# A change to a kernel

A Trainium2 kernel in Tile. Each change is traced through the code before it is run; then its result is given, and at the end why.

## The inputs

From the reference program:

~~~python
D_MODEL = 1024
BATCH = 1
SEQ = 2048
DEPTH = 2
GRID_W = 64
CHUNK = 128
Q_BLOCK = 128
D_A = D_MODEL // 2
H_A = 8
HD_A = D_A // H_A
D_B = D_MODEL // 2
HEAD_DIM = 64
H_B = D_B // HEAD_DIM
KV_HEADS = 2
Q_PER_KV = H_B // KV_HEADS
D_KV = KV_HEADS * HEAD_DIM
ROPE_AXIS_DIM = HEAD_DIM // 2
ROPE_THETA = 10000.0
EPS = 1e-6
SPLITS = (D_A, D_A, D_A, D_B, D_KV, D_KV, D_B)
D_IN = sum(SPLITS)
D_MIX = D_A + D_B
kernel_name = "hybrid_gmlp_axial_gqa_encoder"
_drawn_inputs = setup_inputs
def setup_inputs(seed: int = 0) -> dict:
    key = jax.random.key(seed)
    ks = jax.random.split(key, 12)
    f32 = jnp.float32
    x = jax.random.normal(ks[0], (BATCH, SEQ, D_MODEL), f32)
    w_in = jax.random.normal(ks[1], (DEPTH, D_MODEL, D_IN), f32) * D_MODEL ** -0.5
    w_out = jax.random.normal(ks[2], (DEPTH, D_MIX, D_MODEL), f32) * D_MIX ** -0.5
    pre_g = 1.0 + 0.05 * jax.random.normal(ks[3], (DEPTH, D_MODEL), f32)
    post_g = 1.0 + 0.05 * jax.random.normal(ks[4], (DEPTH, D_MODEL), f32)
    ln_a_g = 1.0 + 0.05 * jax.random.normal(ks[5], (DEPTH, D_A), f32)
    ln_a_b = 0.02 * jax.random.normal(ks[6], (DEPTH, D_A), f32)
    spatial_w = jax.random.normal(ks[7], (DEPTH, H_A, CHUNK, CHUNK), f32) * CHUNK ** -0.5
    spatial_b = 1.0 + 0.05 * jax.random.normal(ks[8], (DEPTH, H_A, CHUNK), f32)
    q_norm_g = 1.0 + 0.05 * jax.random.normal(ks[9], (DEPTH, HEAD_DIM), f32)
    k_norm_g = 1.0 + 0.05 * jax.random.normal(ks[10], (DEPTH, HEAD_DIM), f32)
    return {"x": x, "w_in": w_in, "w_out": w_out, "pre_g": pre_g, "post_g": post_g,
            "ln_a_g": ln_a_g, "ln_a_b": ln_a_b, "spatial_w": spatial_w, "spatial_b": spatial_b,
            "q_norm_g": q_norm_g, "k_norm_g": k_norm_g}
def setup_inputs(seed=0):
    import zlib
    import numpy as np
    out = dict(_drawn_inputs(seed))
    spreads = {}
    factors = {'ln_a_b': 3.579, 'q_norm_g': 8.0, 'k_norm_g': 8.0}
    for name, (base, spread) in spreads.items():
        noise = np.random.default_rng([zlib.crc32(name.encode()), seed]).standard_normal(out[name].shape)
        drawn = base * np.exp(spread * noise) if base else spread * noise
        out[name] = __import__('jax').numpy.asarray(drawn.astype(out[name].dtype))
    for name, factor in factors.items():
        out[name] = (out[name] * factor).astype(out[name].dtype)
    return out
~~~

## The kernel

This version passes the check below. Parts that the changes do not touch are left out, as marked.

~~~python
from contextlib import ExitStack
import concourse.bass as bass
import concourse.tile as tile
from concourse import bass_utils, mybir
from concourse.bass import ds, ts
from concourse.masks import make_identity
from concourse._compat import with_exitstack
F32 = mybir.dt.float32
F32R = mybir.dt.float32r
F16 = mybir.dt.float16
I32 = mybir.dt.int32
AF = mybir.ActivationFunctionType
ALU = mybir.AluOpType
AX = mybir.AxisListType
PSUM = bass.MemoryType.PSUM
DRAM = bass.MemoryType.DRAM
P = 128
D = 1024
ND = D // P
GRP = 512
TPG = GRP // P
NH = 8
HD = 64
NKV = 2
EPS = 1e-6
WB = 256
C_U, C_VA, C_GA, C_Q, C_K, C_GB = 0, 512, 1024, 1536, 2048, 2304
RSQRT_MAGIC = float(0x5F3759DF)
EXP_SHIFT = 4.1588830833596715
EXP_BITS = 0x7F800000
V_TOP = float(268 << 23)
NORM_SCALE = -8192.0 / D ** 0.5
@with_exitstack
def encoder(ctx: ExitStack, tc, x, w_in, w_out, pre_g, post_g, ln_a_g, ln_a_b,
            spatial_w, spatial_b, q_norm_g, k_norm_g, rope, out):
    nc = tc.nc
    S = x.shape[1]
    DEPTH = w_in.shape[0]
    NT = S // P
    NG = S // GRP
    HN = 2
    HALF = min(2, NG)
    const = ctx.enter_context(tc.tile_pool(name="const", bufs=1))
    big = ctx.enter_context(tc.tile_pool(name="big", bufs=6))
    wp = ctx.enter_context(tc.tile_pool(name="wp", bufs=6))
    fp = ctx.enter_context(tc.tile_pool(name="fp", bufs=10))
    rowp = ctx.enter_context(tc.tile_pool(name="rowp", bufs=5))
    lay = ctx.enter_context(tc.tile_pool(name="lay", bufs=1))
    small = ctx.enter_context(tc.tile_pool(name="small", bufs=2))
    psum = ctx.enter_context(tc.tile_pool(name="psum", bufs=1, space=PSUM))
    dram = ctx.enter_context(tc.tile_pool(name="dram", bufs=1, space=DRAM))
    def big_t(shape, name, dt=F32R):
        return big.tile(shape, dt, name=name, tag="big")
    def w_t(shape, name, dt=F32R):
        return wp.tile(shape, dt, name=name, tag="w")
    def f_t(name, n=GRP, dt=F32):
        return fp.tile([P, n], dt, name=name, tag="f")
    def row_t(name, shape=(P, D), dt=F32):
        return rowp.tile(list(shape), dt, name=name, tag="row")
    def ps_t(name):
        return psum.tile([P, GRP], F32, name=name, tag="ps", bufs=7)
    class Pinned:
        def __init__(self, engine):
            self.engine = engine
        def __getattr__(self, name):
            call = getattr(self.engine, name)
            def f(*args, **kw):
                return tc.keep_in_program_order(call(*args, **kw))
            return f
    PE, ACT, DVE, POOL = Pinned(nc.tensor), Pinned(nc.scalar), Pinned(nc.vector), Pinned(nc.gpsimd)
    ident = const.tile([P, P], F32, name="ident")
    make_identity(nc, ident)
    ones1 = const.tile([1, P], F32, name="ones1")
    nc.vector.memset(ones1, 1.0)
    two = const.tile([P, 32], F32, name="two")
# ... lines 76 to 79 left out
    one_h = const.tile([P, 32], F16, name="one_h")
    nc.vector.memset(one_h, 1.0)
    shift = const.tile([P, 1], F32, name="shift")
    nc.vector.memset(shift, EXP_SHIFT)
    ws_d = dram.tile([P, 2, NH * P], F32, name="ws_d")
    xn_d = [[dram.tile([P, D], F32, name=f"xn_{l}_{t}") for t in range(NT)] for l in range(DEPTH - 1)]
    q_d = [dram.tile([NH, 2, HD, GRP], F16, name=f"q_d{g}") for g in range(NG)]
    m_d = [dram.tile([NH, GRP], F16, name=f"m_d{g}") for g in range(NG)]
    gb_d = [dram.tile([P, TPG, NH * HD], F32, name=f"gb_d{g}") for g in range(NG)]
    y_d = [dram.tile([P, ND, 2, GRP], F32, name=f"y_d{g}") for g in range(NG)]
    h_d = [dram.tile([P, D], F32, name=f"h_d{t}") for t in range(HN * TPG)]
    a_d = [dram.tile([P, D], F32, name=f"a_d{j}") for j in range(TPG)]
    z_d = [dram.tile([P, 4, GRP], F32, name=f"z_d{g}") for g in range(NG)]
    def x_src(l, t):
        return x[0, t * P:(t + 1) * P, :] if l == 0 else xn_d[l - 1][t]
    def x_dst(l, t):
        return out[0, t * P:(t + 1) * P, :] if l == DEPTH - 1 else xn_d[l][t]
    def rsqrt_steps(ms, n, tag, v):
        y = small.tile([P, n], F32, name="rs_y", tag=f"rs_y{tag}")
        t = small.tile([P, n], F32, name="rs_t", tag=f"rs_t{tag}")
        steps = [lambda: v.tensor_scalar(y.bitcast(I32), ms.bitcast(I32), -0.5, RSQRT_MAGIC, ALU.mult, ALU.add)]
        for _ in range(3):
            steps += [lambda: v.tensor_tensor(t, y, y, ALU.mult),
                      lambda: v.scalar_tensor_tensor(t, t, -0.5, ms, ALU.mult, ALU.mult),
                      lambda: v.scalar_tensor_tensor(y, t, 1.5, y, ALU.add, ALU.mult)]
        return y, steps
    def rsqrt_row_steps(ss, z, tag, v):
        m = small.tile([P, 1], F32, name="rs_m", tag=f"rs_m{tag}")
        t = small.tile([P, 1], F32, name="rs_t", tag=f"rs_t{tag}")
        steps = [lambda: v.tensor_scalar(m, ss[:, 0:1], ss[:, 1:2], D * EPS, ALU.add, ALU.add),
                 lambda: v.tensor_scalar(z.bitcast(I32), m.bitcast(I32), -0.5, RSQRT_MAGIC, ALU.mult, ALU.add)]
        for c in (-3.0, -12.0, -768.0):
            steps += [lambda: v.tensor_scalar(t, z, z, m, ALU.mult, ALU.mult),
                      lambda c=c: v.tensor_scalar(z, t, c, z, ALU.add, ALU.mult)]
        return steps
    def rsqrt(ms, n, tag):
        y, steps = rsqrt_steps(ms, n, tag, nc.vector)
        for f in steps:
            f()
        return y
    class Obj:
        pass
    class Background:
        def __init__(self):
            self.now = 0
            self.jobs = []
        def add(self, delay, f):
            self.jobs.append((self.now + delay, f))
            self.jobs.sort(key=lambda j: j[0])
        def tick(self):
            self.now += 1
            for _ in range(2):
                if self.jobs and self.jobs[0][0] <= self.now:
                    self.jobs.pop(0)[1]()
        def flush(self):
            while self.jobs:
                self.jobs.pop(0)[1]()
    sums = psum.tile([P, GRP], F32, name="sums")
    bg = Background()
    PASSES = ((0, 0), (0, 1), (1, 0))
    class Project:
        def __init__(self, l):
            self.l = l
            self.stores = []
        def begin(self):
            self.g_pre = lay.tile([P, ND], F32, name="g_pre", bufs=2)
            raw = self.load_w([C_K])
            nc.sync.dma_start(self.g_pre, pre_g[self.l].rearrange("(t p) -> p t", p=P))
            self.w_kv = self.split_w(raw)
        def gains(self):
            l = self.l
            self.two = lay.tile([P, 32], F32, name="two_v")
            self.gain_q = lay.tile([P, 2, HD], F32, name="gain_q")
            self.gain_k = lay.tile([P, 2, HD], F32, name="gain_k")
# ... lines 154 to 159 left out
            top = small.tile([P, 2, 2], F32, name="g_top")
            e = small.tile([P, 2], F32, name="g_exp")
            inv = small.tile([P, 2], F32, name="g_inv")
            for i, gain in enumerate((self.gain_q, self.gain_k)):
                nc.vector.tensor_reduce(top[:, i, 0:1], gain[:, 0], AX.X, ALU.max)
                nc.vector.tensor_reduce(top[:, i, 1:2], gain[:, 0], AX.X, ALU.min, negate=True)
            nc.vector.tensor_tensor(e, top[:, :, 0], top[:, :, 1], ALU.max)
            ei = e.bitcast(I32)
            nc.vector.tensor_scalar(ei, ei, EXP_BITS, None, ALU.bitwise_and)
            nc.vector.tensor_scalar(ei, ei, float(97 << 23), float(157 << 23), ALU.max, ALU.min)
            nc.vector.tensor_scalar(inv.bitcast(I32), ei, -1.0, float(254 << 23), ALU.mult, ALU.add)
            for i, gain in enumerate((self.gain_q, self.gain_k)):
                nc.vector.tensor_scalar(gain, gain, inv[:, i:i + 1], None, ALU.mult)
            self.unit = lay.tile([P, 1], F32, name="unit", bufs=2)
            nc.vector.tensor_scalar(self.unit, e[:, 0:1], e[:, 1:2], HD ** -0.5, ALU.mult, ALU.mult)
        def spatial_weights(self):
            l = self.l
            self.lng = lay.tile([P, 4], F32, name="lng")
            nc.sync.dma_start(self.lng, ln_a_g[l].rearrange("(t p) -> p t", p=P))
            self.zbias = lay.tile([P, 4, P], F32, name="zbias")
            wsT = row_t("wsT")
            for hf in range(2):
                raw = f_t("fa")
                nc.sync.dma_start(raw.rearrange("p (g j) -> p g j", g=4),
                                  spatial_w[l, 4 * hf:4 * hf + 4].rearrange("g i j -> i g j"))
                hi = f_t("fh", dt=F32R)
                lo = f_t("fl", dt=F32R)
                def t(hf=hf, raw=raw, hi=hi, lo=lo):
                    ps = ps_t("pt")
                    for g in range(4):
                        PE.transpose(ps[:, g * P:(g + 1) * P], raw[:, g * P:(g + 1) * P], ident)
                    sl = slice(hf * GRP, (hf + 1) * GRP)
                    nc.vector.tensor_copy(wsT[:, sl], ps)
                    nc.scalar.copy(hi, wsT[:, sl])
                    nc.gpsimd.tensor_tensor(lo, wsT[:, sl], hi.bitcast(F32), ALU.subtract)
                    nc.sync.dma_start(ws_d[:, 0, sl], hi.bitcast(F32))
                    nc.sync.dma_start(ws_d[:, 1, sl], lo.bitcast(F32))
                bg.add(WS_DELAY + 2 * hf, t)
            lnb = f_t("fb")
            nc.sync.dma_start(lnb, ln_a_b[l].partition_broadcast(P))
            sb = row_t("sb_row", (1, D))
            nc.sync.dma_start(sb, spatial_b[l:l + 1].rearrange("o g i -> o (g i)"))
            for c in range(4):
                def b(c=c):
                    ps = ps_t("pt")
                    PE.matmul(ps[:, 0:2 * P], lnb[:, c * P:(c + 1) * P], wsT[:, 2 * c * P:(2 * c + 2) * P],
                              start=True, stop=False)
                    PE.matmul(ps[:, 0:2 * P], ones1, sb[:, 2 * c * P:(2 * c + 2) * P], start=False, stop=True)
                    nc.vector.tensor_copy(self.zbias[0:HD, c, :], ps[0:HD, 0:P])
                    nc.vector.tensor_copy(self.zbias[HD:P, c, :], ps[HD:P, P:2 * P])
                bg.add(WS_DELAY + 8 + 2 * c, b)
        def load_w(self, cols):
            raw = w_t([P, ND, WB], "w_raw", F32)
            n = WB // len(cols)
            for i, c in enumerate(cols):
                nc.sync.dma_start(raw[:, :, i * n:(i + 1) * n],
                                  w_in[self.l, :, c:c + n].rearrange("(d p) e -> p d e", p=P))
            return raw
        def split_w(self, raw):
            hi = w_t([P, ND, WB], "w_hi")
            lo = w_t([P, ND, WB], "w_lo")
            for d in range(ND):
                g = self.g_pre[:, d:d + 1]
                nc.scalar.activation(hi[:, d], raw[:, d], AF.Copy, scale=g)
                nc.vector.scalar_tensor_tensor(lo[:, d], raw[:, d], g, hi.bitcast(F32)[:, d],
                                               ALU.mult, ALU.subtract)
            return hi, lo
        def hT_jobs(self, g, tail=False):
            hT = [big_t([P, 2, ND // 2, GRP], "hT") for _ in range(2)]
            xs = [None] * TPG
            act, dve = (ACT, DVE) if tail else (nc.scalar, nc.vector)
            def prep(j):
                def f():
                    done = self.l > 0 and g < HN
                    src = h_d[g * TPG + j] if done else x_src(self.l, g * TPG + j)
                    if done:
                        xs[j] = xt = [f_t("x_h") for _ in range(2)]
                        for i in range(2):
                            nc.sync.dma_start(xt[i], src[:, i * GRP:(i + 1) * GRP])
                        return
                    row = row_t("x_t")
                    xs[j] = xt = [row[:, 0:GRP], row[:, GRP:D]]
                    nc.sync.dma_start(row, src)
                    junk = ps_t("sq")
                    parts = small.tile([P, 2], F32, name="ss_x", bufs=4)
                    for i in range(2):
                        nc.scalar.activation(junk, xt[i], AF.Square, accum_out=parts[:, i:i + 1])
                    z = small.tile([P, 1], F32, name="rs_x", bufs=4)
                    for f in rsqrt_row_steps(parts, z, "x", nc.vector):
                        f()
                    for i in range(2):
                        nc.vector.tensor_scalar(xt[i], xt[i], z, 1.0 / NORM_SCALE, ALU.mult, ALU.mult)
                return f
            def trans(j, q):
                def f():
                    ps = ps_t("pt").rearrange("p (d t) -> p d t", d=4)
                    for d in range(4):
                        PE.transpose(ps[:, d, :], xs[j][q][:, d * P:(d + 1) * P], ident)
                    sl = slice(j * P, (j + 1) * P)
                    act.copy(hT[q][:, 0, :, sl], ps)
                    dve.tensor_tensor(hT[q][:, 1, :, sl], ps, hT[q].bitcast(F32)[:, 0, :, sl], ALU.subtract)
                return f
            return hT, [prep(j) for j in range(TPG)], [trans(j, q) for j in range(TPG) for q in range(2)]
        def proj_tok(self, hT, j, w, ps=None, c0=0):
            if ps is None:
                ps = ps_t("pp")
            n = 0
            for a, b in PASSES:
                for d in range(ND):
                    PE.matmul(ps[:, c0:c0 + WB], hT[d // 4][:, a, d % 4, j * P:(j + 1) * P], w[b][:, d, :],
                              start=(n == 0), stop=(n == 3 * ND - 1))
                    n += 1
                bg.tick()
            return ps
        def proj_ch(self, hT, w, c0):
            ps = ps_t("pp")
            n = 0
            for a, b in PASSES:
                for d in range(ND):
                    PE.matmul(ps, w[b][:, d, c0:c0 + P], hT[d // 4][:, a, d % 4, :],
                              start=(n == 0), stop=(n == 3 * ND - 1))
                    n += 1
                    if n % 4 == 0:
                        bg.tick()
            return ps
        def rope_rows(self, g, gain):
            cs = f_t("fa").rearrange("p (t a d) -> p t a d", t=TPG, a=2)
            nc.sync.dma_start(cs.rearrange("p t a d -> p t (a d)"),
                              rope[g * GRP:(g + 1) * GRP, :].rearrange("(t p) e -> p t e", p=P))
            nc.gpsimd.tensor_tensor(cs, cs, gain.unsqueeze(1).broadcast_to([P, TPG, 2, HD]), ALU.mult)
            return cs
        def norm_rope(self, banks, n, tb):
            ms = small.tile([P, len(banks), 2, n], F32, name="ms_q", tag=f"ms_q{n}")
# ... lines 293 to 312 left out
        def banked(self, hT, w):
            banks = []
            for i in range(TPG // 2):
                ps = self.proj_tok(hT, 2 * i, w)
                banks.append(self.proj_tok(hT, 2 * i + 1, w, ps, WB))
            return banks
# ... lines 319 to 329 left out
                    def trans(t=g * TPG + 2 * i + j, j=j, kk=kk):
                        pk = ps_t("pt")
                        for k in range(NKV):
                            PE.transpose(pk[:, k * P:(k + 1) * P], kk[:, NKV * j + k], ident)
                        pk = pk[:, 0:NKV * P].rearrange("p (k s) -> p k s", k=NKV)
                        tt = slice(t * P, (t + 1) * P)
                        nc.scalar.copy(k_st[:, :, tt], pk)
                        nc.vector.tensor_tensor(k_lo[0:HD, :, tt], pk[0:HD], k_st[0:HD, :, tt], ALU.subtract)
# ... lines 338 to 357 left out
        def do_va(self, g, vs, ws):
            mv = small.tile([P, TPG, 2], F32, name="mv_v")
            ms = small.tile([P, TPG], F32, name="ms_v")
            for j, v in enumerate(vs):
                st = small.tile([P, 6], F32, name="st_v")
# ... lines 363 to 366 left out
            for j, vh in enumerate(vs):
                nc.vector.tensor_scalar(vh, vh, mv[:, j, 0:1], rs[:, j:j + 1], ALU.subtract, ALU.mult)
                s = Obj()
                def split(s=s, vh=vh):
                    s.hi = f_t("fh", dt=F32R)
                    s.lo = f_t("fl", dt=F32R)
                    nc.scalar.copy(s.hi, vh)
                    nc.gpsimd.tensor_tensor(s.lo, vh, s.hi.bitcast(F32), ALU.subtract)
                def mix(c, s=s, j=j):
                    if c == 0:
                        s.zt = f_t("fb").rearrange("p (c i) -> p c i", c=4)
                    pz = ps_t("pt")
                    cs, gs = slice(c * P, (c + 1) * P), slice(2 * c * P, (2 * c + 2) * P)
# ... lines 380 to 387 left out
                    if c == 3:
                        nc.sync.dma_start(z_d[g][:, :, j * P:(j + 1) * P], s.zt)
                bg.add(1 + 5 * j, split)
                for c in range(4):
                    bg.add(VA_DELAY + 5 * j + c, lambda c=c, mix=mix: mix(c))
        def do_gate(self, g, c, pg, pu):
            z = f_t("fb")
            nc.sync.dma_start(z, z_d[g][:, c, :])
            th = f_t("fa")
            nc.scalar.activation(th, pg, AF.Tanh, scale=0.5)
            nc.vector.scalar_tensor_tensor(th, th, 1.0, pg, ALU.add, ALU.mult)
            nc.vector.tensor_tensor(th, pu, th, ALU.mult)
            nc.vector.scalar_tensor_tensor(th, th, 0.5, z, ALU.mult, ALU.mult)
            hi = f_t("fh", dt=F32R)
            lo = f_t("fl", dt=F32R)
            nc.scalar.copy(hi, th)
            nc.gpsimd.tensor_tensor(lo, th, hi.bitcast(F32), ALU.subtract)
            nc.sync.dma_start(y_d[g][:, c, 0], hi.bitcast(F32))
            nc.sync.dma_start(y_d[g][:, c, 1], lo.bitcast(F32))
        def do_gb(self, g, banks, b):
            for i, ps in enumerate(banks):
                th = f_t("fa")
                nc.scalar.activation(th, ps, AF.Tanh, scale=0.5)
                nc.vector.scalar_tensor_tensor(th, th, 1.0, ps, ALU.add, ALU.mult)
                nc.sync.dma_start(gb_d[g][:, 2 * i:2 * i + 2, b * WB:(b + 1) * WB],
                                  th.rearrange("p (t e) -> p t e", t=2))
        def scale_v(self):
            v32, v16 = self.kv[2:]
            top = small.tile([P, 2], F32, name="v_top")
            row = small.tile([1, 1], F32, name="v_row")
            e = small.tile([P, 1], F32, name="v_exp")
            nc.vector.tensor_reduce(top[:, 0:1], v32.rearrange("p t k d -> p (t k d)"), AX.X, ALU.max)
            nc.vector.tensor_reduce(top[:, 1:2], v32.rearrange("p t k d -> p (t k d)"), AX.X, ALU.min, negate=True)
            nc.vector.tensor_tensor(top[:, 0:1], top[:, 0:1], top[:, 1:2], ALU.max)
            def spread():
                ps = ps_t("pt")
                PE.transpose(ps[0:1, 0:P], top[:, 0:1], ident)
                nc.vector.tensor_reduce(row, ps[0:1, 0:P], AX.X, ALU.max)
            def spread_row():
                self.top = ps_t("pt")
                PE.matmul(self.top[:, 0:1], ones1, row, start=True, stop=True)
            def scale():
                nc.vector.tensor_copy(e, self.top[:, 0:1])
                ei = e.bitcast(I32)
                nc.vector.tensor_scalar(ei, ei, EXP_BITS, None, ALU.bitwise_and)
                nc.vector.tensor_scalar(ei, ei, float(64 << 23), None, ALU.max)
                nc.vector.tensor_scalar(ei, ei, -1.0, V_TOP, ALU.mult, ALU.add)
                nc.vector.tensor_scalar(self.two, two, e, None, ALU.mult)
            def apply(i):
                def f():
                    t = slice(4 * i, 4 * i + 4)
                    hi = v16[:, t, :, 0:HD]
                    nc.scalar.activation(hi, v32[:, t], AF.Copy, scale=e)
                    nc.vector.scalar_tensor_tensor(v16[:, t, :, HD:2 * HD], v32[:, t], e, hi, ALU.mult, ALU.subtract)
                return f
            bg.add(6, spread)
            bg.add(11, spread_row)
            bg.add(13, scale)
            for i in range(NT // 4):
                bg.add(14 + i, apply(i))
        def run(self, kv, first, last_jobs, first_wo):
            self.kv = kv
            hTs = {0: first}
            halves = [list(range(h, min(h + HALF, NG))) for h in range(0, NG, HALF)]
            w_kv = self.w_kv
            for n, gs in enumerate(halves):
                if len(gs) > 1:
                    hTs[gs[1]], preps, trans = self.hT_jobs(gs[1])
                    late = self.l == 0 and n == 0
                    for j, f in enumerate(preps):
                        if late:
                            bg.add(8 + j, f)
                        else:
                            f()
                    for m, f in enumerate(trans):
                        bg.add((13 if late else T_DELAY) + 3 * m // 2, f)
                if n == 0:
                    self.gains()
                w = self.split_w(self.load_w([C_Q]))
                for i, g in enumerate(gs):
                    if i == 0:
                        for f in self.stores:
                            f()
                        self.stores = []
                    if i == len(gs) - 1:
                        raw = self.load_w([C_Q + WB])
                    self.do_kv(g, self.banked(hTs[g], w_kv))
                    if i == len(gs) - 1:
                        w_next = self.split_w(raw)
                        raw = self.load_w([C_VA])
# ... lines 478 to 486 left out
                raw = self.load_w([C_VA + WB])
                ws = [row_t("ws", dt=F32R) for _ in range(2)]
                for i in range(2):
                    nc.sync.dma_start(ws[i].bitcast(F32), ws_d[:, i])
                w = [w, self.split_w(raw)]
                raw = self.load_w([C_GB])
                for g in gs:
                    vs = []
                    for j in range(TPG):
                        ps = self.proj_tok(hTs[g], j, w[0])
                        self.proj_tok(hTs[g], j, w[1], ps, WB)
                        v = f_t("fv")
                        nc.scalar.copy(v, ps)
                        vs.append(v)
                    self.do_va(g, vs, ws)
                w = self.split_w(raw)
                blocks = [[C_GB + WB]] + [[C_GA + c * P, C_U + c * P] for c in range(4)]
                if n + 1 < len(halves):
                    blocks.append([C_K])
                if n + 1 == len(halves):
                    self.scale_v()
                    last_jobs()
# ... lines 509 to 515 left out
                for c in range(4):
                    raw = self.load_w(blocks.pop(0)) if blocks else None
                    for i, g in enumerate(gs):
                        if i == len(gs) - 1 and c == 3 and n + 1 < len(halves):
                            g2 = halves[n + 1][0]
                            hTs[g2], preps, trans = self.hT_jobs(g2)
                            for j in range(TPG):
                                preps[j]()
                            for m, f in enumerate(trans):
                                bg.add(6 + 2 * m, f)
                        pg = self.proj_ch(hTs[g], w, 0)
                        pu = self.proj_ch(hTs[g], w, P)
                        self.do_gate(g, c, pg, pu)
                        if i == 0 and c == 3 and n + 1 == len(halves):
                            hTs[g] = None
                            first_wo()
                        if i == 0 and raw is not None:
                            w_next = self.split_w(raw)
                    w = w_next
                w_kv = w
                bg.flush()
    KK_DELAY = 20
    Q_DELAY = 16
    PRE = 8
    SHARE_0 = 15
    SHARE = 15
    T_DELAY = 9
    VA_DELAY = 9
    LAG = 3
    LAG_LO = 3
    BATCH = 8
    N_HI = 12
    N_F = 4
    N_LO = 12
    LAST_0 = 5
    LAST_1 = 12
    WS_DELAY = 18
    def attend(l, kv, nxt):
        k_st, k_lo, _, v16 = kv
        wo = [[], []]
        g_post = None
        def wout_steps(cs, act, dve):
            for b in range(2):
                wo[b].append(big_t([P, ND // 2, D], "wo"))
            def step(c, hf):
                def f():
                    if hf == 0:
                        step.raw = row_t("wo_raw")
                        nc.sync.dma_start(step.raw, w_out[l, c * P:(c + 1) * P, :])
                    sl = slice(hf * GRP, (hf + 1) * GRP)
                    hi = wo[0][c // 4][:, c % 4, sl]
                    act.copy(hi, step.raw[:, sl])
                    dve.tensor_tensor(wo[1][c // 4][:, c % 4, sl], step.raw[:, sl], hi.bitcast(F32), ALU.subtract)
                return f
            return [step(c, hf) for c in cs for hf in range(2)]
        units = [(qb, h) for qb in range(NG) for h in range(NH)]
        later = {}
        def at(k, f):
            later.setdefault(k, []).append(f)
        state = [Obj() for _ in units]
        pairs = [Obj() for _ in range(len(units) // 2)]
        def load_qm(u):
            qb, h = units[u]
            s = state[u]
            s.qm = f_t("q_m", dt=F16)
            nc.sync.dma_start(s.qm, q_d[qb][h].rearrange("a d t -> (a d) t"))
            s.mx = small.tile([P, TPG, NG], F32, name="mx", bufs=3)
        def load_q(u):
            qb, h = units[u]
            s = state[u]
            s.qs = f_t("q_st", dt=F16)
            nc.sync.dma_start(s.qs, q_d[qb][h].rearrange("a d t -> (a d) t"))
            s.q2 = f_t("q2", dt=F16)
            nc.sync.dma_start(s.q2[0:HD], q_d[qb][h, 0])
            nc.sync.dma_start(s.q2[HD:HD + 1], m_d[qb][h:h + 1])
        def max_step(u, n, pe, dve):
            s = state[u]
            j, c = n // NG, n % NG
            kv = units[u][1] // (NH // NKV)
            ps = ps_t("pmax")
            pe.matmul(ps, s.qm[:, j * P:(j + 1) * P], k_st[:, kv, c * GRP:(c + 1) * GRP], start=True, stop=True)
            dve.tensor_reduce(s.mx[:, j, c:c + 1], ps, AX.X, ALU.max)
        def max_row(u, dve):
            s = state[u]
            s.m = small.tile([P, TPG], F32, name="m_neg", bufs=3)
            dve.tensor_reduce(s.m, s.mx, AX.X, ALU.max, negate=True)
        def stack_max(u, pe, act):
            s = state[u]
            qb, h = units[u]
            ps = ps_t("t2")
            pe.transpose(ps[0:TPG, 0:P], s.m, ident)
            rows = small.tile([TPG, P], F16, name="m_rows")
            act.copy(rows, ps[0:TPG, 0:P])
            nc.sync.dma_start(m_d[qb][h].rearrange("(t p) -> t p", p=P), rows)
        def finish(u, k):
            qb, h = units[u]
            side = h % 2
            s, pr = state[u], pairs[u // 2]
            r, o = slice(side * HD, (side + 1) * HD), slice((1 - side) * HD, (2 - side) * HD)
            def half():
                if side == 0:
                    pr.o = f_t("o_pair")
                ACT.copy(pr.o[r], s.po[o])
            def whole():
                DVE.tensor_tensor(pr.o[r], s.po[r], pr.o[r], ALU.add)
            def den_t():
                s.ds = f_t("den")
                DVE.transpose(s.ds, sums)
            def den():
                s.pd = ps_t("pd")
                rows = s.ds.rearrange("p (t c j) -> p t c j", c=4, j=32)
                for c in range(4):
                    PE.matmul(s.pd[32 * c:32 * c + 32, 0:TPG], layers[l].two, rows[:, :, c, 0], start=True, stop=True)
            def rden():
                s.rd = small.tile([P, TPG], F32, name="rden")
                DVE.reciprocal(s.rd, s.pd[:, 0:TPG])
            def gate():
                gv = pr.gb[:, :, r]
                DVE.tensor_tensor(gv, gv, s.rd.unsqueeze(2).broadcast_to([P, TPG, HD]), ALU.mult)
            def gate_t():
                pr.pg = ps_t("pg")
                for j in range(TPG):
                    PE.transpose(pr.pg[:, j * P:(j + 1) * P], pr.gb[:, j, :], ident)
            def mul():
                DVE.tensor_tensor(pr.o, pr.pg, pr.o, ALU.mult)
            def split():
                y_hi = f_t("y_hi", dt=F32R)
                y_lo = f_t("y_lo", dt=F32R)
                ACT.copy(y_hi, pr.o)
                (DVE if u + 1 == len(units) else POOL).tensor_tensor(y_lo, pr.o, y_hi.bitcast(F32), ALU.subtract)
                if (qb, h) == units[-1]:
                    last_y.extend([y_hi, y_lo])
                    return
                c = 4 + h // 2
                nc.sync.dma_start(y_d[qb][:, c, 0], y_hi.bitcast(F32))
                nc.sync.dma_start(y_d[qb][:, c, 1], y_lo.bitcast(F32))
            if u + 1 == len(units):
                for n, f in ((0, den_t), (0, den), (1, rden), (1, gate), (1, half), (1, whole), (2, gate_t), (2, mul),
                             (2, split)):
                    at(k + n, f)
                return
            at(k, half)
            at(k, whole)
            at(k, den_t)
            narrow.append(den)
            at(k + BATCH, rden)
            at(k + BATCH + 1, gate)
            if side == 0:
                return
            at(k + BATCH + 3, gate_t)
            at(k + BATCH + 4, mul)
            at(k + BATCH + 5, split)
        narrow = []
        post_queue = []
        last_y = []
        def part_steps():
            seq = []
            for j in range(TPG):
                s = Obj()
                def load(s=s, j=j):
                    s.y = w_t([P, ND, 2, P], "y_t")
                    nc.sync.dma_start(s.y.bitcast(F32)[:, 0:4], y_d[NG - 1][:, 0:4, :, j * P:(j + 1) * P])
                    s.o = row_t("o_t")
                def mm(n, c, a, b, hf, s=s):
                    def f():
                        if n == 0:
                            s.ps = ps_t("pout")
                        PE.matmul(s.ps, s.y[:, c, a, :], wo[b][0][:, c, hf * GRP:(hf + 1) * GRP],
                                  start=(n == 0), stop=(n == 11))
                    return f
                def evac(hf, s=s, j=j):
                    def f():
                        ACT.copy(s.o[:, hf * GRP:(hf + 1) * GRP], s.ps)
                        if hf == 1:
                            nc.sync.dma_start(a_d[j], s.o)
                    return f
# ... lines 692 to 695 left out
                seq.append((load, body))
            order = [seq[0][0]] + [lambda: None] * 12
            for j in range(TPG):
                if j + 1 < TPG:
# ... lines 700 to 702 left out
        def product(s, lhs, c, b, hf, start, stop):
            PE.matmul(s.ps[hf], lhs, wo[b][c // 4][:, c % 4, hf * GRP:(hf + 1) * GRP], start=start, stop=stop)
        def out_steps(qb):
            loads, bodies = [], []
            for j in range(TPG):
                t = qb * TPG + j
                s = Obj()
                s.ps = [None, None]
                def load(s=s, j=j):
                    s.y = w_t([P, ND, 2, P], "y_t")
                    for cs in (slice(0, 4), slice(4, ND)):
                        nc.sync.dma_start(s.y.bitcast(F32)[:, cs], y_d[qb][:, cs, :, j * P:(j + 1) * P])
                def begin(s=s, t=t):
                    s.x = row_t("x_r")
                    nc.sync.dma_start(s.x, x_src(l, t))
                    s.o = row_t("o_t")
                    s.ss = small.tile([P, 2], F32, name="ss_o", bufs=4)
                def mm(n, c, a, b, s, hf):
                    def f():
                        if n == 0:
                            s.ps[hf] = ps_t("pout")
                        product(s, s.y[:, c, a, :], c, b, hf, n == 0, n == 3 * ND - 1)
                    return f
                def evac(s, hf, t):
                    def f():
                        sl = slice(hf * GRP, (hf + 1) * GRP)
                        ACT.activation(s.o[:, sl], s.ps[hf], AF.Square, accum_out=s.ss[:, hf:hf + 1])
                        DVE.tensor_tensor(s.o[:, sl], s.ps[hf], g_post[:, sl], ALU.mult)
                        if hf == 1:
                            post_queue.extend(post_steps(s, t))
                    return f
                body = [begin]
                for hf in range(2):
                    mms = [(c, a, b) for c in range(ND) for a, b in PASSES]
                    body += [mm(n, *m, s, hf) for n, m in enumerate(mms)] + [evac(s, hf, t)]
                loads.append(load)
                bodies.append(body)
            seq = [loads[0], loads[1]]
            for j, body in enumerate(bodies):
                seq += body
                if j + 2 < TPG:
                    seq.append(loads[j + 2])
            return seq
        def last_steps():
            qb = NG - 1
            held = TPG // 2
            tiles = [Obj() for _ in range(TPG)]
            def load_y(i):
                def f():
                    y = w_t([P, ND, 2, P], "y_t").rearrange("p c a t -> p (c a t)")[:, 0:3 * 4 * P]
                    y = y.rearrange("p (c a t) -> p c a t", c=3, a=2)
                    nc.sync.dma_start(y.bitcast(F32), y_d[qb][:, 4:ND - 1, :, i * 2 * P:(i + 1) * 2 * P])
                    for k in range(2):
                        s = tiles[2 * i + k]
                        s.y = y[:, :, :, k * P:(k + 1) * P]
                        s.ps = [None, None]
                return f
            def load_part(i):
                def f():
                    while post_queue:
                        post_queue.pop(0)()
                    for j in (2 * i, 2 * i + 1):
                        tiles[j].o = row_t("o_t")
                        nc.sync.dma_start(tiles[j].o, a_d[j])
                        tiles[j].ss = small.tile([P, 2], F32, name="ss_o", bufs=4)
                return f
            def load_x(i):
                def f():
                    x = w_t([P, 2, D], "x_w", F32)
                    for k in range(2):
                        tiles[2 * i + k].x = x[:, k]
                        nc.sync.dma_start(x[:, k], x_src(l, qb * TPG + 2 * i + k))
                return f
            def mm(s, hf, n, c, a, b, stop):
                def f():
                    if n == 0:
                        s.ps[hf] = ps_t("pout")
                    product(s, s.y[:, c - 4, a, :], c, b, hf, n == 0, stop)
                return f
            def rest(s, j, hf):
                def f():
                    if j >= held:
                        s.ps[hf] = ps_t("pout")
                    for n, (a, b) in enumerate(PASSES):
                        product(s, last_y[a][:, j * P:(j + 1) * P], ND - 1, b, hf, n == 0 and j >= held, n == 2)
                return f
            def add(s, hf):
                def f():
                    o = s.o[:, hf * GRP:(hf + 1) * GRP]
                    DVE.tensor_tensor(o, s.ps[hf], o, ALU.add)
                return f
            def square(s, hf):
                def f():
                    ACT.activation(s.ps[hf], s.o[:, hf * GRP:(hf + 1) * GRP], AF.Square,
                                   accum_out=s.ss[:, hf:hf + 1])
                return f
            def post(i):
                def f():
                    both = [post_steps(tiles[j], qb * TPG + j, last=True) for j in (2 * i, 2 * i + 1)]
                    for pair in zip(*both):
                        post_queue.extend(pair)
                return f
            seq = []
            for j, s in enumerate(tiles):
                for hf in range(2):
                    mms = [(c, a, b) for c in range(4, ND - 1) for a, b in PASSES]
                    seq += [mm(s, hf, n, *m, j >= held and n == 8) for n, m in enumerate(mms)]
                    if j >= held:
                        seq.append(add(s, hf))
# ... lines 812 to 821 left out
        def post_steps(s, t, last=False):
            z = small.tile([P, 1], F32, name="rs_o", bufs=4)
            def gain(i):
                sl = slice(i * WB, (i + 1) * WB)
                return lambda: POOL.tensor_tensor(s.o[:, sl], s.o[:, sl], g_post[:, sl], ALU.mult)
            def add(hf):
                def f():
                    sl = slice(hf * GRP, (hf + 1) * GRP)
                    DVE.scalar_tensor_tensor(s.o[:, sl], s.o[:, sl], z, s.x[:, sl], ALU.mult, ALU.add)
                    if last and nxt is None:
                        nc.sync.dma_start(x_dst(l, t)[:, sl], s.o[:, sl])
                return f
            steps = ([gain(i) for i in range(D // WB)] if last else []) + rsqrt_row_steps(s.ss, z, "o", DVE) + [add(0), add(1)]
            def store():
                nc.sync.dma_start(x_dst(l, t), s.o)
# ... lines 837 to 840 left out
            if nxt is not None and t < HN * TPG:
                ss = small.tile([P, 2], F32, name="ss_o", bufs=4)
                zh = small.tile([P, 1], F32, name="rs_o", bufs=4)
                def square(hf):
                    sl = slice(hf * GRP, (hf + 1) * GRP)
                    return lambda: ACT.activation(s.x[:, sl], s.o[:, sl], AF.Square, accum_out=ss[:, hf:hf + 1])
                def scale(hf):
                    sl = slice(hf * GRP, (hf + 1) * GRP)
                    return lambda: DVE.tensor_scalar(s.x[:, sl], s.o[:, sl], zh, 1.0 / NORM_SCALE,
                                                     ALU.mult, ALU.mult)
                steps += [square(0), square(1)] + rsqrt_row_steps(ss, zh, "o", DVE) + [scale(0), scale(1)]
                steps.append(lambda: nc.sync.dma_start(h_d[t], s.x))
            return steps
        total = len(units) * NT
        fill = []
        fill_to = NH * NT
        pre = min(PRE, len(units) - 2)
        steps = TPG * NG
        span = ((len(units) - 1) * NT - 16) // (len(units) - pre)
        def before():
            n0 = 0
            for u in range(pre):
                bg.add(max(n0 - 10, 0), lambda u=u: load_qm(u))
                for n in range(steps):
                    bg.add(n0 + 4 + n, lambda u=u, n=n: max_step(u, n, PE, nc.vector))
                bg.add(n0 + steps + 6, lambda u=u: max_row(u, nc.vector))
                bg.add(n0 + steps + 8, lambda u=u: stack_max(u, PE, nc.scalar))
                n0 += steps
            bg.add(n0 + 4, lambda: load_q(0))
            bg.add(n0 + 4, lambda: load_qm(pre))
        def first_wo():
            nonlocal g_post
            g_post = row_t("g_post")
            nc.sync.dma_start(g_post, post_g[l].partition_broadcast(P))
            nc.scalar.mul(g_post, g_post, 1.0 / NORM_SCALE)
            for f in wout_steps(range(4), nc.scalar, nc.vector):
                f()
        yield before, first_wo
        both = [w_t([P, 8, GRP], "p_parts", F16) for _ in range(3)]
        both = [b[:, n] for b in both for n in range(8)]
        his, los = both[:N_HI], both[N_HI:]
        fs = w_t([P, N_F, GRP], "p_f", F32)
        def p_hi(k):
            return his[k % N_HI]
        def p_f(k):
            return fs[:, k % N_F]
        def p_lo(k):
            return los[k % N_LO]
        for n, f in enumerate(wout_steps(range(4, ND), ACT, DVE)):
            at(12 + 12 * n, f)
        at(1, lambda: fill.extend(part_steps()))
        for u in range(1, len(units)):
            at(u * NT - 10, lambda u=u: load_q(u))
        for u in range(pre, len(units)):
            k0 = (u - pre) * span
            if k0 >= 8:
                at(k0 - 8, lambda u=u: load_qm(u))
            for n in range(steps):
                at(k0 + n * span // steps, lambda u=u, n=n: max_step(u, n, PE, DVE))
            at(k0 + span + 1, lambda u=u: max_row(u, DVE))
            at(k0 + span + 3, lambda u=u: stack_max(u, PE, ACT))
        def load_gb(u):
            qb, h = units[u]
            pairs[u // 2].gb = f_t("gb").rearrange("p (t e) -> p t e", t=TPG)
            nc.sync.dma_start(pairs[u // 2].gb, gb_d[qb][:, :, (h // 2) * P:(h // 2 + 1) * P])
        def pop_fill(n):
            for _ in range(n):
                if fill and fill[0] is None:
                    if not last_y:
                        return
                    fill.pop(0)
                if fill:
                    fill.pop(0)()
        def weight(k):
            return 2 if k >= total - 2 * NT else 1
        end = total + LAG_LO
        def sub_lo(k, engine):
            engine.tensor_tensor(p_lo(k), p_f(k), p_hi(k), ALU.subtract)
        def dve_share(k):
            n = SHARE_0 if k < NH * NT else SHARE
            return k * n // 100 != (k + 1) * n // 100
        def begin_last():
            nonlocal fill_to
            assert not fill
            fill.extend(last)
            fill_to = end + LAST_1
        load, last = last_steps()
        if nxt is not None:
            at(end + 3, nxt.begin)
        at(total - LAST_0 - 7, load)
        at(total - LAST_0, begin_last)
        for k in range(end + 4):
            if k < total:
                u, i = k // NT, k % NT
                s = state[u]
                kv = units[u][1] // (NH // NKV)
                if i == 0 and units[u][1] % 2 == 0:
                    load_gb(u)
                ss = slice(i * P, (i + 1) * P)
                sp = ps_t("sp")
                PE.matmul(sp, k_st[:, kv, ss], s.qs, start=True, stop=False)
                PE.matmul(sp, k_lo[0:HD + 1, kv, ss], s.q2[0:HD + 1], start=False, stop=True)
                ACT.activation(p_hi(k), sp, AF.Exp, bias=shift, scale=layers[l].unit)
                ACT.activation(p_f(k), sp, AF.Exp, bias=shift, scale=layers[l].unit)
                if not dve_share(k):
                    sub_lo(k, POOL)
            for _ in range(2):
                if post_queue:
                    post_queue.pop(0)()
            kb = k - 1
            if 0 <= kb < total and dve_share(kb):
                sub_lo(kb, DVE)
            for f in later.pop(k, []):
                f()
            if k >= end:
                pop_fill((4, 5, 20)[min(k - end, 2)])
            elif fill:
                room = sum(weight(q) for q in range(k, max(k + 1, fill_to)))
                pop_fill(-(-len(fill) * weight(k) // room))
            kb = k - LAG
            if 0 <= kb < total:
                u, i = kb // NT, kb % NT
                s = state[u]
                kv = units[u][1] // (NH // NKV)
                if i == 0:
                    s.po = ps_t("po")
                PE.matmul(s.po, v16[:, i, kv, :], p_hi(kb), start=(i == 0), stop=False)
            kb = k - LAG_LO
            if 0 <= kb < total:
                u, i = kb // NT, kb % NT
                s = state[u]
                kv = units[u][1] // (NH // NKV)
                if i % BATCH == BATCH - 1:
                    while narrow:
                        narrow.pop(0)()
                    for n in range(i - BATCH + 1, i + 1):
                        kn = kb - i + n
                        q = n % 2 * HD
                        for c in range(0, HD, 32):
                            PE.matmul(s.po[q + c:q + c + 32], v16[:, n, kv, c:c + 32], p_lo(kn),
                                      start=False, stop=(n >= NT - 2))
                        q = HD - q
                        PE.matmul(sums[q:q + 32], one_h, p_lo(kn), start=(n < 2), stop=(n >= NT - 2))
                        PE.matmul(sums[q + 32:q + HD], one_h, p_hi(kn), start=(n < 2), stop=(n >= NT - 2))
                if i == NT - 1:
                    finish(u, k + 1)
                    if units[u][1] == NH - 1 and u + 1 < len(units):
                        fill_to = min(k + 16 + NH * NT, total - LAST_0)
                        at(k + 16, lambda qb=units[u][0]: fill.extend(out_steps(qb)))
        assert not later
        if nxt is not None:
            nxt.first, preps, trans = nxt.hT_jobs(0, True)
            for j in range(TPG):
                bg.add(1 + j, preps[j])
                bg.add(6 + 4 * j, trans[2 * j])
                bg.add(8 + 4 * j, trans[2 * j + 1])
        n = 0
        while fill:
            pop_fill(1)
            n += 1
            if n % 2 == 0:
                bg.tick()
            for _ in range(2):
                if post_queue:
                    post_queue.pop(0)()
        bg.flush()
        while post_queue:
            post_queue.pop(0)()
    layers = [Project(l) for l in range(DEPTH)]
    layers[0].first, preps, trans = layers[0].hT_jobs(0)
    for j in range(TPG):
        preps[j]()
        if j == 0:
# ... lines 1014 to 1019 left out
    for l in range(DEPTH):
        k_t = big_t([P, 2, NKV, S], "k_t", F16)
        kv = [k_t[:, 0], k_t[:, 1]]
        v_t = big_t([P, 2, NT * NKV * HD], "v_st")
        kv.append(v_t.bitcast(F32)[:, 0].rearrange("p (t k d) -> p t k d", t=NT, k=NKV))
        kv.append(v_t.bitcast(F16)[:, 1].rearrange("p (t k d) -> p t k d", t=NT, k=NKV))
        nc.vector.memset(kv[1][HD:HD + 1], 1.0)
        att = attend(l, kv, layers[l + 1] if l + 1 < DEPTH else None)
        layers[l].run(kv, layers[l].first, *next(att))
        for _ in att:
            pass
_INS = ['x', 'w_in', 'w_out', 'pre_g', 'post_g', 'ln_a_g', 'ln_a_b', 'spatial_w', 'spatial_b',
        'q_norm_g', 'k_norm_g']
def _rope_table(seq):
    import numpy as np
    pos = np.arange(seq)
    inv = (np.float32(10000.0) ** (-np.arange(0, 32, 2, dtype=np.float32) / np.float32(32))).astype(np.float32)
    parts = []
    for p in (pos // 64, pos % 64):
        ang = p.astype(np.float32)[:, None] * inv[None, :]
        parts.append((np.cos(ang), np.sin(ang)))
    c = np.concatenate([parts[0][0], parts[0][0], parts[1][0], parts[1][0]], axis=1)
    s = np.concatenate([-parts[0][1], parts[0][1], -parts[1][1], parts[1][1]], axis=1)
    return np.ascontiguousarray(np.concatenate([c, s], axis=1).astype(np.float32))
def kernel(**inputs):
# ... lines 1045 to 1054 left out
    for name, a in given:
        arrays[f"in_{name}_dram"] = a
        args.append(nc.dram_tensor(f"in_{name}_dram", a.shape, _mybir.dt.from_np(a.dtype), kind="ExternalInput").ap())
    args.append(nc.dram_tensor("out_0_dram", shape, _mybir.dt.float32, kind="ExternalOutput").ap())
# ... lines 1059 to 1063 left out
~~~

## The check

Each version is built for the chip and then run in the instruction-level simulator with its race detector on. The run must end, and the outputs must be finite and agree with the reference within bounds. A version can fail by a data race, a semaphore race, a deadlock, NaN or inf, wrong values, a read of memory that it has not written, or a refusal by the build. The simulator fills memory that was never written with NaN and refuses most reads of bytes that still belong to an earlier tile. Tile gives a tile its slot at its first write; tiles of one tag take their slots in the order in which the code first writes them, while other ready work may be reordered; a deadlock over slots is found when the kernel is built.

## Change 1, to the kernel above

~~~diff
--- before.py
+++ after.py
@@ -42,7 +42,7 @@
     HALF = min(2, NG)
     const = ctx.enter_context(tc.tile_pool(name="const", bufs=1))
     big = ctx.enter_context(tc.tile_pool(name="big", bufs=6))
-    wp = ctx.enter_context(tc.tile_pool(name="wp", bufs=6))
+    wp = ctx.enter_context(tc.tile_pool(name="wp", bufs=8))
     fp = ctx.enter_context(tc.tile_pool(name="fp", bufs=10))
     rowp = ctx.enter_context(tc.tile_pool(name="rowp", bufs=5))
     lay = ctx.enter_context(tc.tile_pool(name="lay", bufs=1))
@@ -543,10 +543,10 @@
     VA_DELAY = 9
     LAG = 3
     LAG_LO = 3
-    BATCH = 8
-    N_HI = 12
+    BATCH, BATCH_END = 16, 8
+    N_HI = 20
     N_F = 4
-    N_LO = 12
+    N_LO = 20
     LAST_0 = 5
     LAST_1 = 12
     WS_DELAY = 18
@@ -583,9 +583,9 @@
         def load_q(u):
             qb, h = units[u]
             s = state[u]
-            s.qs = f_t("q_st", dt=F16)
+            q = f_t("q_st", 2 * GRP, F16)
+            s.qs, s.q2 = q[:, 0:GRP], q[:, GRP:2 * GRP]
             nc.sync.dma_start(s.qs, q_d[qb][h].rearrange("a d t -> (a d) t"))
-            s.q2 = f_t("q2", dt=F16)
             nc.sync.dma_start(s.q2[0:HD], q_d[qb][h, 0])
             nc.sync.dma_start(s.q2[HD:HD + 1], m_d[qb][h:h + 1])
         def max_step(u, n, pe, dve):
@@ -658,13 +658,17 @@
             at(k, whole)
             at(k, den_t)
             narrow.append(den)
-            at(k + BATCH, rden)
-            at(k + BATCH + 1, gate)
+            n = batch(u + 1)
+            at(k + n, rden)
+            at(k + n + 1, gate)
             if side == 0:
+                at(k + n - 8, lambda: load_gb(u))
                 return
-            at(k + BATCH + 3, gate_t)
-            at(k + BATCH + 4, mul)
-            at(k + BATCH + 5, split)
+            at(k + n + 3, gate_t)
+            at(k + n + 4, mul)
+            at(k + n + 5, split)
+        def batch(u):
+            return BATCH_END if u >= len(units) - 3 else BATCH
         narrow = []
         post_queue = []
         last_y = []
@@ -876,7 +880,7 @@
             for f in wout_steps(range(4), nc.scalar, nc.vector):
                 f()
         yield before, first_wo
-        both = [w_t([P, 8, GRP], "p_parts", F16) for _ in range(3)]
+        both = [w_t([P, 8, GRP], "p_parts", F16) for _ in range((N_HI + N_LO) // 8)]
         both = [b[:, n] for b in both for n in range(8)]
         his, los = both[:N_HI], both[N_HI:]
         fs = w_t([P, N_F, GRP], "p_f", F32)
@@ -934,8 +938,6 @@
                 u, i = k // NT, k % NT
                 s = state[u]
                 kv = units[u][1] // (NH // NKV)
-                if i == 0 and units[u][1] % 2 == 0:
-                    load_gb(u)
                 ss = slice(i * P, (i + 1) * P)
                 sp = ps_t("sp")
                 PE.matmul(sp, k_st[:, kv, ss], s.qs, start=True, stop=False)
@@ -970,10 +972,11 @@
                 u, i = kb // NT, kb % NT
                 s = state[u]
                 kv = units[u][1] // (NH // NKV)
-                if i % BATCH == BATCH - 1:
+                size = batch(u)
+                if i % size == size - 1:
                     while narrow:
                         narrow.pop(0)()
-                    for n in range(i - BATCH + 1, i + 1):
+                    for n in range(i - size + 1, i + 1):
                         kn = kb - i + n
                         q = n % 2 * HD
                         for c in range(0, HD, 32):
@@ -985,8 +988,8 @@
                 if i == NT - 1:
                     finish(u, k + 1)
                     if units[u][1] == NH - 1 and u + 1 < len(units):
-                        fill_to = min(k + 16 + NH * NT, total - LAST_0)
-                        at(k + 16, lambda qb=units[u][0]: fill.extend(out_steps(qb)))
+                        fill_to = min(k + BATCH + 8 + NH * NT, total - LAST_0)
+                        at(k + BATCH + 8, lambda qb=units[u][0]: fill.extend(out_steps(qb)))
         assert not later
         if nxt is not None:
             nxt.first, preps, trans = nxt.hT_jobs(0, True)
~~~

### Trace

1. Hunks in order.
- `wp` bufs 6→8: tag "w", SBUF.
- `BATCH` 8→16, `BATCH_END` 8, `N_HI` and `N_LO` 12→20: the p_hi and p_lo rings.
- `load_q`: one `[P, 2*GRP]` F16 tile of tag "f" replaces two; `qs` and `q2` are its halves.
- `finish`: delays use `batch(u + 1)`; `load_gb` is queued here; new `batch`.
- `both`: 3→5 tiles of tag "w".
- Main loop: `load_gb` removed.
- Lo and `sums` matmuls (PSUM `po`, `sums`) grouped by `batch(u)`.
- `fill_to` and `out_steps` delay 16→24.

2. Slot sizes, bytes per partition.
- "w": `[P, 8, 256]` fp32 = 8192; y_t 8·2·128·4 = 8192; p_parts 8·512·2 = 8192; p_f 4·512·4 = 8192; x_w 2·1024·4 = 8192. Eight slots are 65536, up from 49152, a growth of 16384.
- "big": hT 2·4·512·4 = 16384; k_t 2·2·2048·2 = 16384; v_st 2·2048·4 = 16384; wo 4·1024·4 = 16384. Six slots: 98304.
- "f": 2048 each. The new q tile is 1024·2 = 2048, so the slot does not grow. Ten slots: 20480.
- "row": 4096 × 5 = 20480.
- Sum before: 98304 + 49152 + 20480 + 20480 = 188416 (184 KiB). Sum after: 204800 (200 KiB).

3. The limit. The Trainium skill, "SBUF — State Buffer", gives 224 KiB active per partition and about 208 KiB usable after 16 KiB of DMA-descriptor scratch. That leaves about 8,000 for `const`, `lay` and `small`. Do they fit? Tile pads SBUF tiles to 32 bytes per partition, and a tile on fewer partitions still takes its bytes on all of them.
- `const`: ident 512, ones1 512, two 128, one_h 64, shift 32 = 1248. Lines 76 to 79 are left out.
- `lay`: g_pre 2·32 = 64, two_v 128, gain_q 512, gain_k 512, unit 64, lng 32, zbias 4·128·4 = 2048; total 3360.
- `small`, printed lines, bufs 2 unless given. g_top, g_exp, g_inv 192. ss_x 128, rs_x 128. rs_m and rs_t for "x" and "o" 256. ss_o 128, rs_o 128. mv_v, ms_v, st_v 192. v_top, v_row, v_exp 192. mx 64·3 = 192, m_neg 96. m_rows 256·2 = 512. rden 64. Subtotal 2208.
- `small`, partly unseen: ms_q for n = 2 or 4 is 32 to 64 bytes × 2 per tag, about 192 in all. Its rsqrt y and t, and those of `do_va`, add about 512.
- Total about 1248 + 3360 + 2208 + 704 = 7520. With step 2: 212320, which is about 500 bytes under about 212,800.
The printed lines fit narrowly. Tiles in the left-out lines of gains, norm_rope, do_kv, do_q and do_va cannot be counted, so a refusal for space is possible but not shown.

4. Slots of tag "w" during attention. Before: 3 parts + `fs` = 4 held, 2 free. After: 5 + 1 = 6 held of 8, again 2 free. `out_steps` keeps at most two y_t alive, since `loads[j + 2]` follows body j. The pressure in `load_y`, `load_x` and `nxt.begin` is no higher than the earlier count. `(20 + 20) // 8 = 5` gives 40 slices: `his` 20, `los` 20. The middle tile holds four of each, in distinct byte ranges.

5. Ring reuse. NT = 16, 32 units, total = 512. `batch(u)` is 16 for u ≤ 28 and 8 for u = 29, 30, 31.
- Unit 0: the group fires at kb = 15, k = 18, and reads kn = 0..15. In trip 18 ACT has already written p_hi(18), slot 18. Slot 0 is next written at k = 20, after the read. The span 0..18 is 19 ≤ 20 slots.
- Unit 10: kb = 175, k = 178, kn = 160..175, slots 0..15. Steps 176..178 sit in slots 16..18, with no overlap.
- p_lo(15) is traced at k = 15 (POOL) or k = 16 (DVE), before 18.
- Units 29 to 31 need only 11 slots.
- `start=(n < 2)` and `stop=(n >= NT - 2)` depend on n only, so the flags are unchanged. p_f with N_F = 4 is read at k or k+1.

6. `sums` reuse. With F = `k + 1` passed to `finish(u)`: F = 16u + 19. `den_t` reads `sums` at F. The next unit first writes `sums` at kb = 16(u+1) + size − 1, so k = F + size − 1, after the read in trace order.

7. `den` before `rden`. `narrow` is popped in the group of unit u+1, at trip F + batch(u+1) − 1. `rden` is at F + n with n = batch(u+1), one trip later.
- u = 0: F = 19, den at 34, rden 35, gate 36.
- u = 28: n = 8, F = 467, den 474, rden 475.
- u = 30: F = 499, den 506, rden 507.
- u = 31 takes the early branch, with its own `den` at F = 515.
`narrow.append(den)` occurs after the pop of the same trip, so it waits for the next unit.

8. The moved `load_gb`. It is queued at F + n − 8 for side 0.
- n = 16: F + 8, nine trips before `gate` at F + 17.
- n = 8 (u = 28, 30): key F. `finish` runs in trip F − 1 after that trip's pop, so key F is still popped, and `gate` at F + 9 follows.
- The name `load_gb` is defined later in `attend` but resolved at call time. `gb_d` is written in `do_gb`, before attention. Tile orders the DMA and the DVE read through the tile.

9. Pair order. For u = 1: F = 35, gate 52, gate_t 54, mul 55, split 56. The side-0 gate at 36 precedes them. For u = 29: F = 483, split 496. For u = 31: `gate_t` at 517 follows the gate of u = 30 at 508. The largest key is 518 (`end + 3`), and the loop runs to 518, so `assert not later` holds.

10. `out_steps` against `split`. For h = 7, split is at F + 21 = k + 22 and `out_steps` at k + 24; for qb = 0 that is 152 against 154. The `y_d` store is traced before the load. `fill_to` for qb = 2: k = 386, min(538, 507) = 507. At k = 506 room is one weight, so the whole rest pops, and `assert not fill` at 507 holds.

11. The merged q tile. `qs` is fully written. `q2` rows 0..64 are written, and only `s.q2[0:HD + 1]` is read. Three HWDGE DMAs write disjoint bytes with F16 on both sides, so there is no cast. The offset of 1024 bytes is aligned.

12. Slots of "f" (10). Around trip 52 to 56 these are alive: q of two units (2), q_m (2), o_pair of two pairs (2, the new one from F = 51), den (1, at most 2), gb (1 to 2; next load at 59), y_hi and y_lo (2, brief). That is about 9 to 10. Merging q saves two slots and the late gb load saves one. A wait for a slot points at readers traced earlier, which gives no cycle while the count stays at or under 10.

13. Slots of "ps" (7). po(u) is now freed at F as before, and po(u+1) overlaps by one trip. pd lives two trips and pg two. Outside `last_steps` and `stack_max`, with pout 1, pmax 1 and sp 1, pd (F+15..F+16) beside at most two po gives 2 + 1 + 1 + 1 + 1 = 6, which fits.

14. Forecast. No certain fault follows from the printed lines. The first possible one is a space refusal: about 212320 of about 212,800 bytes, with unseen small tiles uncounted. Second is a slot deadlock on "f". The riskiest new access is the ring read of p_hi(kn) sixteen deep, closed by `N_HI = 20` against a span of 19. A pass is expected, by a narrow margin.

Verdict before the run: it passes the check (chance of passing: 66 in 100).

### Result

The version passed the check. It also gave the right result on a Trainium2 chip.

## Why change 1 passed

A near version deadlocked:

~~~text
DeadlockException: Deadlock detected!
Tile y_t_10010 (needed by I-10011, InstDMACopy from kernel.py::717) is waiting for a slot of tag 'w' of pool 'wp' (bufs=8); all of that tag's slots are held by p_f_7042, p_parts_7037, p_parts_7038, p_parts_7039, p_parts_7040, p_parts_7041, y_t_9522, y_t_9525.
Tile y_hi_9499 (needed by I-9501, InstTensorCopy from kernel.py::68) is waiting for a slot of tag 'f' of pool 'fp' (bufs=10); all of that tag's slots are held by den_9434, gb_9079, o_pair_8926, o_pair_9431, q2_9226, q2_9464, q_m_9203, q_m_9496, q_st_9224, q_st_9462.
[cut]
~~~

From that version to this one:

~~~diff
--- before.py
+++ after.py
@@ -584,7 +584,7 @@
             qb, h = units[u]
             s = state[u]
-            s.qs = f_t("q_st", dt=F16)
+            q = f_t("q_st", 2 * GRP, F16)
+            s.qs, s.q2 = q[:, 0:GRP], q[:, GRP:2 * GRP]
             nc.sync.dma_start(s.qs, q_d[qb][h].rearrange("a d t -> (a d) t"))
-            s.q2 = f_t("q2", dt=F16)
             nc.sync.dma_start(s.q2[0:HD], q_d[qb][h, 0])
             nc.sync.dma_start(s.q2[HD:HD + 1], m_d[qb][h:h + 1])
@@ -663,4 +663,5 @@
             at(k + n + 1, gate)
             if side == 0:
+                at(k + n - 8, lambda: load_gb(u))
                 return
             at(k + n + 3, gate_t)
@@ -938,6 +939,4 @@
                 s = state[u]
                 kv = units[u][1] // (NH // NKV)
-                if i == 0 and units[u][1] % 2 == 0:
-                    load_gb(u)
                 ss = slice(i * P, (i + 1) * P)
                 sp = ps_t("sp")
~~~

The tightest place is tag "f" of `fp` (`bufs=10`), 2048 bytes a slot. With `BATCH` 16, `split` of a pair runs at F + 21, so the tiles of two pairs and two units overlap. The deciding rule comes from the message: a tile's first write waits while all slots of its tag are held, and Tile reports a cycle at build time.

In the near version `y_hi_9499` waits on ten holders: den, gb, two o_pair, two q_m, two q_st and two q2. `q = f_t("q_st", 2 * GRP, F16)` puts `qs` and `q2` into one slot (1024·2 = 2048 bytes). The two q2 holders vanish and eight remain.

The near version also called `load_gb(u)` at `i == 0`. For u = 2 that is trip 32, while the gb of pair 0 lives until `gate_t` at 54. `at(k + n - 8, lambda: load_gb(u))` moves it to 59, after `split` at 56, so no gb tile is alive at `split`. The pair's own gb is freed by `gate_t` before `split`, so the gb among the ten holders is the next pair's, and the move removes it: seven holders remain, and y_hi and y_lo make nine. Neither edit alone was run.

The `y_t_10010` wait on "w" is likely downstream; the message is cut and does not name the cycle. A build deadlock gives no program, so the near version never reached a chip.

The trace in hindsight. Step 12 decided it: it named the merged q tile and the late gb load as savings on "f". Its "gb (1 to 2" is false: one gb lives until 54 and none from then until 59. Its own list sums to 10 to 12, not "about 9 to 10"; at `split` the count is seven holders plus y_hi and y_lo, 9. It ranked this risk second, behind space; the near version failed on it.

Step 9 is false in "The largest key is 518 (`end + 3`)": that key exists only when `nxt is not None`; the last layer's largest is 517. The assert holds either way.

Step 3 rested on left-out lines (its 704 bytes are a guess); step 4 on part of `last_steps`. The build settles the space and slot doubts.

To carry over. When a change lengthens the delay between a tile's first write and its last read in a shared tag, list by name the tiles of that tag alive at the latest-scheduled allocation and compare the count with `bufs`. Merging two half-slot tiles into one slot, or loading later, lowers that count.
